# A change to a kernel

A Trainium2 kernel in raw Bass. Each change is traced through the code before it is run; then its result is given, and at the end why.

## The inputs

From the reference program:

~~~python
D_MODEL = 1024
BATCH = 1
SEQ = 512
DEPTH = 1
CHUNK = 64
D_MIX = D_MODEL
HEAD_DIM = 64
ATT_WIDTH = 3 * D_MIX // 8
ATT_HEADS = ATT_WIDTH // HEAD_DIM
ATT_PAST_CHUNKS = 8
ATT_BAND = (ATT_PAST_CHUNKS + 1) * CHUNK
REL_CLIP = 128
ML_WIDTH = 3 * D_MIX // 8
ML_HEADS = ML_WIDTH // HEAD_DIM
CONV_WIDTH = 4
GLA_WIDTH = D_MIX - ATT_WIDTH - ML_WIDTH
GLA_HEADS = 4
GLA_DV = GLA_WIDTH // GLA_HEADS
GLA_DK = GLA_DV // 2
GLA_KW = GLA_HEADS * GLA_DK
GLA_RANK = 16
GLA_TAU = 16.0
IN_SPLITS = (ATT_WIDTH, ATT_WIDTH, ATT_WIDTH, ATT_WIDTH,
             ML_WIDTH, ML_WIDTH, ML_WIDTH, ML_WIDTH, ML_HEADS, ML_HEADS, ML_WIDTH,
             GLA_KW, GLA_KW, GLA_WIDTH, GLA_RANK, GLA_WIDTH)
D_IN = sum(IN_SPLITS)
EPS = 1e-6
NEG = -1e30
DEPTH_2 = 2
MEM_LEN = 256
N_MIXERS = 3
N_MIX_HEADS = 12
MIX_WIDTH = N_MIX_HEADS * HEAD_DIM
N_MEM_HEADS = 4
MEM_WIDTH = N_MEM_HEADS * HEAD_DIM
OUT_WIDTH = MIX_WIDTH + MEM_WIDTH
Q_BLOCK = 128
MLA_Q_RANK = 256
MLA_KV_RANK = 128
def setup_inputs(seed=0):
    out = dict(first_inputs(seed))
    for name, value in second_inputs(seed + 1).items():
        if name != "x":
            out[name + "_2"] = value
    return out
def setup_inputs(seed=0):
    import zlib
    import numpy as np
    out = dict(_drawn_inputs(seed))
    spreads = {}
    factors = {'b_alpha': 3.353,
     'rel_bias': 8.0,
     'mem_norm_2': 8.0,
     'mem_q_gain_2': 8.0,
     'mem_k_gain_2': 8.0,
     'fox_q_gain_2': 3.997,
     'fox_k_gain_2': 4.813,
     'mla_qa_norm_2': 8.0,
     'mla_kva_norm_2': 5.508,
     'mla_q_gain_2': 8.0,
     'mla_k_gain_2': 8.0,
     'ffn_conv_b_2': 5.606}
    for name, (base, spread) in spreads.items():
        noise = np.random.default_rng([zlib.crc32(name.encode()), seed]).standard_normal(out[name].shape)
        drawn = base * np.exp(spread * noise) if base else spread * noise
        out[name] = jnp.asarray(drawn.astype(out[name].dtype))
    for name, factor in factors.items():
        out[name] = (out[name] * factor).astype(out[name].dtype)
    return out
~~~

## The kernel

This version passes the check below. Parts that the changes do not touch are left out, as marked.

~~~python
from contextlib import ExitStack
import numpy as np
import concourse.bass as bass
from concourse import mybir
F32 = mybir.dt.float32
F32R = mybir.dt.float32r
BF16 = mybir.dt.bfloat16
I32 = mybir.dt.int32
ALU = mybir.AluOpType
ACT = mybir.ActivationFunctionType
AX = mybir.AxisListType.X
P = 128
T = 512
D = 1024
# ... lines 15 to 18 left out
def plan_chunks():
    out = []
    def fm(key, name, l, kt, c0, cols):
        for c in range(c0, c0 + cols, P):
            out.append((key, name, l, 0, kt, c, P))
    def tm(key, name, l, c0, cols, step=384):
        for c in range(c0, c0 + cols, step):
            n = min(step, c0 + cols - c)
            for half in range(2):
                out.append((key, name, l, half * 512, 4, c, n))
    fm("memk", "w_mem_kv_2", None, 8, 0, 256)
# ... lines 30 to 46 stand in the diff
        for half in range(2):
            for ct in range(11):
                c = (11 * half + ct) * P
                fm("up", "ffn_w_up_2", l, 8, c, P)
                fm("up", "ffn_w_up_2", l, 8, FF + c, P)
            for m in range(8):
                out.append(("down", "ffn_w_down_2", l, half * 1408, 11, m * P, P))
    fm("ff", "fox_w_in_2", 0, 8, 2304, 128)
    fm("fm", "fox_w_in_2", 0, 8, 2316, 256)
    fm("fqk", "fox_w_in_2", 0, 8, 0, 1536)
    tm("fv", "fox_w_in_2", 0, 1536, 768)
    tail(0)
    fm("ql", "mla_w_in_2", 0, 8, 0, 256)
    fm("kvl", "mla_w_in_2", 0, 8, 256, 128)
# ... lines 61 to 68 left out
def _vecs():
    at = 0
# ... lines 71 to 82 left out
        self.eng, self.used, self.val = eng, False, 0
# ... lines 84 to 89 left out
    def op(self, eng, fn, deps):
        h = Handle(eng)
        flat = list(self.held[eng])
        self.held[eng] = []
        stack = list(deps)
        while stack:
            d = stack.pop()
            if d is None:
                continue
            if isinstance(d, (list, tuple)) and not (len(d) == 3 and d[0] == "dma"):
                stack.extend(d)
                continue
            if isinstance(d, Handle):
                d.used = True
            flat.append(d)
        if eng == "pool" and self.q[eng]:
            self.q[eng][-1][2].used = True
            flat.append(self.q[eng][-1][2])
        self.q[eng].append((fn, flat, h))
        self.end[eng] = h
        return h
# ... lines 111 to 130 left out
        for fn, deps, h in self.q[eng]:
# ... lines 132 to 145 left out
        self.t, self.free = t, []
    def take(self):
        f, self.free = self.free, None
        assert f is not None, "slot in use"
        return f
    def done(self, *hs):
        self.free = list(hs)
# ... lines 153 to 155 left out
    def take(self):
        s = self.s[self.i % len(self.s)]
        self.i += 1
        return s, s.take()
def build(nc, d, out):
# ... lines 161 to 165 left out
    def sbuf(name, shape, dt=F32, scope=None):
        return (scope or ctx).enter_context(nc.sbuf_tensor(name, shape, dt))
    sems = {e: sem("s_" + e) for e in Queues.ENG}
    def mm(o, lhsT, rhs, start, stop, *deps):
        XTRA[0] += lhsT.dtype == F32
        return q.op("pe", lambda e: e.matmul(o, lhsT, rhs, start=start, stop=stop), deps)
    def mmx(o, lhsT, rhs, start, stop, *deps):
        return q.op("pe", lambda e: e.matmul(o, lhsT, rhs, start=start, stop=stop, skip_group_check=True), deps)
    def tr(o, i, ident, *deps):
        return q.op("pe", lambda e: e.transpose(o, i, ident), deps)
    def act(o, i, f, *deps, bias=0.0, scale=1.0, acc=None):
        if acc is None:
            return q.op("act", lambda e: e.activation(o, i, f, bias=bias, scale=scale), deps)
        return q.op("act", lambda e: e.activation(o, i, f, bias=bias, scale=scale, accum_out=acc), deps)
    def acopy(o, i, *deps):
        return q.op("act", lambda e: e.copy(o, i), deps)
    def tt(o, a, b, op, *deps, eng="dve"):
        return q.op(eng, lambda e: e.tensor_tensor(o, a, b, op), deps)
    def ts(o, a, s1, s2, op0, op1, *deps, eng="dve"):
        if op1 is None:
            return q.op(eng, lambda e: e.tensor_scalar(o, a, s1, None, op0), deps)
        return q.op(eng, lambda e: e.tensor_scalar(o, a, s1, s2, op0, op1), deps)
    def stt(o, a, s, b, op0, op1, *deps, eng="dve"):
        return q.op(eng, lambda e: e.scalar_tensor_tensor(out=o, in0=a, scalar=s, in1=b, op0=op0, op1=op1), deps)
    def cp(o, i, *deps, eng="dve"):
        return q.op(eng, lambda e: e.tensor_copy(o, i), deps)
    def recip(o, i, *deps):
        return q.op("dve", lambda e: e.reciprocal(o, i), deps)
    def red(o, i, op, *deps, negate=None):
        return q.op("dve", lambda e: e.tensor_reduce(o, i, AX, op, negate=negate), deps)
# ... lines 196 to 201 left out
    def dma(o, i, s, *deps):
        n = dcount[id(s)] = dcount.get(id(s), 0) + 16
        q.op("sp", lambda e: e.dma_start(o, i).then_inc(s, 16), deps)
        return ("dma", s, n)
    def table(name):
        end = q.end.get("act")
        q.op("act", lambda e: e.preload_act_table_set(name), ())
        if end is not None:
            q.end["act"] = end
    MUL, ADD, SUB, MAX, MIN = ALU.mult, ALU.add, ALU.subtract, ALU.max, ALU.min
    banks = [Slot(ctx.enter_context(nc.psum_tensor(f"bank{i}", [P, 512], F32))) for i in range(8)]
    RA = Ring(banks[0:7])
    stat = banks[7]
    RS, RT, RO = Ring(banks[0:4]), Ring(banks[4:6]), Ring(banks[6:8])
    ident = sbuf("ident", [P, P])
    identb = sbuf("identb", [P, P], BF16)
    maskb = sbuf("maskb", [P, P], BF16)
    ones = sbuf("ones", [P, P])
# ... lines 220 to 222 left out
    small = sbuf("small", [P, 256])
# ... lines 224 to 226 left out
    RST, RHI, RLO = Ring(stage), Ring(whi), Ring(wlo)
    hhi = sbuf("hhi", [P, 8, T], F32R)
    hlo = sbuf("hlo", [P, 8, T], F32R)
    xT = sbuf("xT", [P, 8, T])
    tmp = Ring([Slot(sbuf(f"tmp{i}", [P, T])) for i in range(5)])
# ... lines 232 to 238 left out
    s_stage = [sem(f"s_w{i}") for i in range(3)]
    s_x, s_c, s_m, s_u = sem("s_x"), sem("s_c"), sem("s_m"), sem("s_u")
    s_out = [sem("s_out0"), sem("s_out1")]
    def col(name, i=0, n=P):
        a = VECS[name][0] + i
        return vc[0:n, a:a + 1]
# ... lines 245 to 250 stand in the diff
    l_vc = dma(vc[:], d["vecs"], s_c)
    l_fb = dma(fb[:], d["fox_b_f_2"].rearrange("a n -> n a"), s_c)
    l_c = l_fb
    offs, at = [], 0
    for (_, _, _, _, kt, _, n) in chunks:
        offs.append(at)
        at += P * kt * n
    class W:
        pass
    state = {"next": 0, "loaded": 0, "split": 0}
    staged, ready = {}, {}
    def load(i):
        _, _, _, _, kt, _, n = chunks[i]
        w = kt * n
        s, free = RST.take()
        k = (RST.i - 1) % 3
        src = d["wts"][offs[i]:offs[i] + P * w].rearrange("(p w) -> p w", p=P)
        staged[i] = (s, dma(s.t[:, 0:w], src, s_stage[k], free))
    def split(i):
        _, _, _, _, kt, _, n = chunks[i]
        w = kt * n
        s, l = staged.pop(i)
        hi, f1 = RHI.take()
        lo, f2 = RLO.take()
# ... lines 275 to 278 left out
        o.hi = hi.t[:, 0:w].rearrange("p (k n) -> p k n", k=kt)
        o.lo = lo.t[:, 0:w].rearrange("p (k n) -> p k n", k=kt)
        o.rdy = b
        o.done = lambda h: (hi.done(h), lo.done(h))
        ready[i] = o
    def ahead(i):
        while True:
            n = state["split"]
            if state["loaded"] < min(len(chunks), n + 3):
                load(state["loaded"])
                state["loaded"] += 1
            elif n < len(chunks) and n <= i + 2 and RHI.s[RHI.i % len(RHI.s)].free is not None:
                split(n)
                state["split"] += 1
            else:
                return
    def weights(key):
        i = state["next"]
        state["next"] += 1
        assert chunks[i][0] == key, (chunks[i], key)
        ahead(i)
        return ready.pop(i)
# ... lines 301 to 303 left out
    c0 = mset(ident[:], 0.0)
    c_id = sel(ident[:], [[-1, P]], ALU.not_equal, 1.0, 0, 1, c0)
# ... lines 306 to 309 left out
    c_1 = mset(ones[:], 1.0)
# ... lines 311 to 313 left out
    c_e = mset(epsc[:], EPS)
    C = [c_id, c_idb, c_mk, c_1, c4, c5, c_e]
    def mm3(o, lh, ll, rh, rl, start, stop, *deps):
        mm(o, lh, rh, start, False, *deps)
        mm(o, lh, rl, False, False)
# ... lines 319 to 331 stand in the diff
    early = []
    def fm_first(keys, xh, xl, kt, n, dep, ring=None):
        w2 = [weights(key) for key in keys]
        bs = [(ring or RA).take() for _ in w2]
        for k in range(kt):
            for w, (b, free) in zip(w2, bs):
                h = mm3(b.t[:, 0:n], w.hi[:, k, :], w.lo[:, k, :], xh[:, k, 0:n], xl[:, k, 0:n],
                        k == 0, k == kt - 1, w.rdy, free, at(dep, k))
# ... lines 340 to 356 stand in the diff
        flip[0] += 1
        return acopy(o, i, *deps) if flip[0] % 2 else cp(o, i, *deps)
    def split_bank(b, h, hi, lo, scale=None):
        n = hi.shape[-1]
        if scale is None:
            a = acopy(hi, b.t[:, 0:n], h)
            z = tt(lo, b.t[:, 0:n], hi.bitcast(F32), SUB, a)
        else:
            a = act(hi, b.t[:, 0:n], ACT.Identity, h, scale=scale)
            z = stt(lo, b.t[:, 0:n], scale, hi.bitcast(F32), MUL, SUB, a)
        b.done(z)
        return z
    def rstd_of(o, i, n, *deps):
        a = act(o, i, ACT.Ln, *deps, scale=1.0 / n, bias=epsc[0:i.shape[0], :])
        return act(o, o, ACT.Exp, a, scale=-0.5)
    def token_rms(src, tiles, at, *deps):
        t, free = tmp.take()
        t2, free2 = tmp.take()
        sc = small[:, at:at + 2 * tiles]
        last = None
        for c in range(tiles):
            for hf in range(2):
                last = act((t, t2)[hf].t[:], src[:, c, hf * 512:(hf + 1) * 512], ACT.Square, *deps, free, free2, last,
                           acc=sc[:, 2 * c + hf:2 * c + hf + 1])
        t.done(last)
        t2.done(last)
        a = tt(small[:, at + 16:at + 16 + tiles], small[:, at:at + 2 * tiles:2], small[:, at + 1:at + 2 * tiles:2], ADD, last)
        return rstd_of(small[:, at + 16:at + 16 + tiles], small[:, at + 16:at + 16 + tiles], D, a), at + 16
    def transpose_tokens(src, tiles, ready_, dst, kts=range(8)):
        r = []
# ... lines 387 to 393 stand in the diff
    r, at_ = token_rms(memt, 2, 160, l_mem, C)
    for c in range(2):
        r2 = ts(memt[:, c, :], memt[:, c, :], small[:, at_ + c:at_ + c + 1], None, MUL, None, r, l_c)
    mh = hhi[:].rearrange("p a b -> p (a b)")[:, 0:2048].rearrange("p (k n) -> p k n", k=8)
    ml = hlo[:].rearrange("p a b -> p (a b)")[:, 0:2048].rearrange("p (k n) -> p k n", k=8)
    mr = transpose_tokens(memt, 2, r2, lambda kt, b, h: split_bank(b, h, mh[:, kt, :], ml[:, kt, :], col("mem_norm", kt)))
    r, at_ = token_rms(xt, 4, 0, l_x, C)
    for c in range(4):
        xr2 = ts(yt[:, c, :], xt[:, c, :], small[:, at_ + c:at_ + c + 1], None, MUL, None, r)
    for m in range(2):
        b, h = fm_tile("memk", mh, ml, 8, 256, mr)
        t, free = tmp.take()
        a = act(t.t[:, 0:256], b.t[:, 0:256], ACT.Square, h, free)
        b2, free = RA.take()
        g = mm(b2.t[:, 0:256], blk[:], t.t[:, 0:256], True, True, a, free, C)
        t2, free = tmp.take()
# ... lines 410 to 428 left out
    def attention(name, heads, dst, post=None, side=None):
# ... lines 430 to 432 left out
        biased = any(h.bias for h in heads)
# ... lines 434 to 437 left out
        S, PR, PT, O = {}, {}, {}, {}
# ... lines 439 to 457 left out
        def soft(t):
# ... lines 459 to 462 left out
            if heads[h].bias:
                s_, f2 = st.take()
                ba, bh = heads[h].bias(i, n)
                z = q.op("dve", lambda e: e.tensor_tensor_reduce(s_.t[:, 0:n], b.t[:, 0:n], ba, 1.0, -3e38, ADD,
                                                                 MAX, m), (g, bh, f2))
                b.done(z)
                z = ts(m, m, -1.0, None, MUL, None, z)
                a = act(p_.t[:, 0:n], s_.t[:, 0:n], ACT.Exp, z, free, bias=m, acc=rs[:, h, i:i + 1])
                s_.done(a)
            else:
                z = red(m, b.t[:, 0:n], MAX, g, negate=True)
                a = act(p_.t[:, 0:n], b.t[:, 0:n], ACT.Exp, z, free, bias=m, acc=rs[:, h, i:i + 1])
                b.done(a)
            PR[t] = (p_, a, n)
        def turn(t):
            p_, a, n = PR.pop(t)
            b, free = RT.take()
            for j in range(n // P):
# ... lines 481 to 487 stand in the diff
            h, i = items[t]
            s_, z, n = PT.pop(t)
            if t % 8 == 0:
                O[t // 8] = RO.take()
            b, free = O[t // 8]
            o = b.t[:, ((h % 2) * 4 + i) * 64:((h % 2) * 4 + i) * 64 + 64]
            for j in range(n // P):
                va, vh = heads[h].v(j)
                g = mm(o, s_.t[:, j * P:(j + 1) * P], va, j == 0, j == n // P - 1, z, vh, free)
            s_.done(g)
            if t % 8 == 7:
                h0 = h - 1
                rr = rs[:, h0:h0 + 2, :]
                a = recip(rr, rr, g)
# ... lines 502 to 524 left out
    def sigmoid_den(o, i, *deps):
        a = act(o, i, ACT.Exp, *deps, scale=-1.0)
        return ts(o, o, 1.0, None, ADD, None, a)
    def log_sigmoid(o, i, rows, n, *deps):
        t, free = tmp.take()
        tt_ = t.t[0:rows, 0:n]
        a = act(tt_, i, ACT.Abs, *deps, free)
        a = act(tt_, tt_, ACT.Exp, a, scale=-1.0)
        a = act(tt_, tt_, ACT.Ln, a, bias=1.0)
        z = stt(o, i, 0.0, tt_, MIN, SUB, a)
        t.done(z)
        return z
    q.mark("att1 proj")
    s1 = ExitStack()
    aqT = sbuf("aqT", [P, 3, T], scope=s1)
# ... lines 540 to 546 stand in the diff
        src = d["rel_ext"][hh:hh + 1, 1:513]
        skew = bass.AP(tensor=src.tensor, offset=src.offset, ap=[[1, P], [1, 512]])
        l_u = dma(U[:, hh, :], skew, s_u, bar)
    u_ok = mset(U[0:64, :, 0:64], NEG, l_u)
    q_, k_ = [], []
    fm_first(("aq", "aq"), hhi, hlo, 8, T, hr)
    for m in range(3):
        b, h = fm_tile("aq", hhi, hlo, 8, T, hr)
        z = act(aqT[:, m, :], b.t[:], ACT.Identity, h, scale=0.125)
        b.done(z)
        q_.append(z)
    for m in range(3):
        b, h = fm_tile("ak", hhi, hlo, 8, T)
# ... lines 560 to 582 stand in the diff
        base = U[:, h, n - 1:n]
        return bass.AP(tensor=base.tensor, offset=base.offset, ap=[base.ap[0], [-1, n]]), u_ok
    q.mark("att1")
    def att_head(h):
# ... lines 587 to 594 stand in the diff
    q.barrier()
    sc.close()
    s1.close()
    q.mark("mlstm proj")
    s2 = ExitStack()
    cqk = sbuf("cqk", [P, 6, T], scope=s2)
    mva = sbuf("mva", [P, 4, 6, 65], scope=s2)
# ... lines 602 to 614 stand in the diff
    gml = sbuf("gml", [P, 384], scope=s2)
# ... lines 616 to 667 stand in the diff
    z = q.op("dve", lambda e: e.tensor_tensor_scan(Am[:], ones[0:6, 0:1].to_broadcast([6, T]), aj[:], 0.0, MUL, MAX), (z,))
# ... lines 669 to 674 stand in the diff
    for c in range(4):
        g = tr(b.t[:, 24 + c * 6:24 + c * 6 + 6], em[:, c * P:(c + 1) * P], ident[0:6, 0:6], z_e)
# ... lines 677 to 692 stand in the diff
    mden = sbuf("mden", [P, 6, 4], scope=s2)
    OFF = [0, 512, 896, 1152]
    HS = {}
    def ml_decay(h):
        ab, free = RT.take()
        ga_ = mm(ab.t[:], ident[0:6, h:h + 1].to_broadcast([6, P]), Am[:], True, True, z_A, free, C)
        s_, f2 = scs.take()
        lasts = []
        for J in range(4):
            n = T - J * P
            dt_, free = dts.take()
            a = act(dt_.t[:, 0:n], ab.t[:, J * P:T], ACT.Exp, ga_, c_ok, free, scale=-1.0, bias=acol[:, J, h:h + 1])
            pz = sel(dt_.t[:, 0:P], [[1, P]], ALU.is_ge, 0.0, 0, -1, a)
# ... lines 706 to 712 stand in the diff
        ab.done(a)
        HS[h] = (s_, lasts)
    def ml_out(h):
        s_, lasts = HS.pop(h)
        b, free = RO.take()
        for i in range(4):
            for J in range(i + 1):
                o = OFF[J] + (i - J) * P
                g = mm(b.t[:, i * 65:(i + 1) * 65], s_.t[:, o:o + P], mva[:, J, h, :], J == 0, J == i,
                       lasts[J], mv_[J], free)
        s_.done(g)
        ov = b.t[:, 0:260].rearrange("p (i n) -> p i n", i=4)
        a = act(mden[:, h, :].unsqueeze(2), ov[:, :, 64:65], ACT.Abs, g)
        z = tt(mden[:, h, :].unsqueeze(2), mden[:, h, :].unsqueeze(2), ecol[:, :, h:h + 1], MAX, a, c_ok)
        z = recip(mden[:, h, :], mden[:, h, :], z)
# ... lines 728 to 766 stand in the diff
    ggn = sbuf("ggn", [P, 256], scope=s3)
    hg = sbuf("hg", [P, 4, 4, 64], scope=s3)
    nref = sbuf("nref", [P, 3], scope=s3)
# ... lines 770 to 776 stand in the diff
    mk_ = []
    for li in range(7):
        s = 64 >> li
        nb = P // (2 * s)
        v4 = msk[:, li, :].rearrange("p (a b s) -> p a b s", a=nb, b=2)[:, :, 1, :]
        z = mset(v4, 1.0, z0)
# ... lines 783 to 805 stand in the diff
            LV[li] = (gk, gq, zk, zq, None, None)
            return
        t, free = tmp.take()
        (k2, f1), (q2, f2) = kl.take(), ql.take()
        if li < 7:
            s = 64 >> li
            nb = T // (2 * s)
            bv = bT[:].rearrange("p (a s) -> p a s", s=2 * s)
            tv = t.t[:].rearrange("p (a s) -> p a s", s=2 * s)
            z = tt(tv, bv, bv[:, :, s - 1:s].to_broadcast([P, nb, 2 * s]), SUB, zb, free)
            a = act(t.t[:], t.t[:], ACT.Abs, z)
            a = act(t.t[:], t.t[:], ACT.Exp, a, scale=-1.0)
            zk2 = tt(k2.t[:], gk[:], t.t[:], MUL, a, zk, f1)
            zq2 = tt(q2.t[:], gq[:], t.t[:], MUL, a, zq, f2, eng="pool")
        else:
            J = li - 8
            n = (3 - J) * P
            e_ = bT[:, J * P + 127:J * P + 128]
# ... lines 824 to 831 stand in the diff
    level(9)
    gv_ = []
    for c, (b, h) in enumerate(tm_group("gv", hhi, hlo, 4, 256)):
# ... lines 835 to 851 stand in the diff
    for at_i, li in enumerate(order):
        K_, Q_, zk2, zq2, k2, q2 = LV.pop(li)
        bs = []
        for h in range(4):
            b, free = RA.take()
            hp = slice(32 * h, 32 * h + 32)
            if li >= 8:
                n = (11 - li) * P
                g = mm(b.t[:, 0:n], K_[hp, 0:P], Q_[hp, 0:n], True, True, zk2, zq2, free)
            else:
                for c in range(4):
                    g = mm(b.t[:, c * P:(c + 1) * P], K_[hp, c * P:(c + 1) * P], Q_[hp, c * P:(c + 1) * P], True,
                           True, zk2, zq2, free)
            bs.append((b, g))
        if k2 is not None:
            k2.done(g)
            q2.done(g)
        if at_i + 2 < len(order):
            level(order[at_i + 2])
        for h, (b, g) in enumerate(bs):
            if li >= 8:
                z = evac(AX_[li - 8][:, h, :], b.t[:, 0:n], g)
                ax_[li - 8, h] = z
            else:
                mb = (msk[:, li, :] if li < 7 else ident[:]).bitcast(I32).unsqueeze(1).to_broadcast([P, 4, P])
                bv4 = b.t[:].rearrange("p (c n) -> p c n", c=4)
                z = q.op("dve", lambda e, h=h, mb=mb, bv4=bv4: e.copy_predicated(ATT[:, :, h, :], mb, bv4),
# ... lines 879 to 888 stand in the diff
            for J in range(i):
# ... lines 890 to 903 stand in the diff
    stats = {"pend": []}
    def stat_begin():
        stats["b"], stats["free"] = stat, stat.take()
        stats["n"] = 0
    def stat_add(k, dep):
        t, f2 = tmp.take()
        stats["pend"].append((t, act(t.t[:], xT[:, k, :], ACT.Square, dep, f2)))
    def stat_sum():
        for t, a in stats["pend"]:
            stats["g"] = mm(stat.t[:], ones[:], t.t[:], stats["n"] == 0, stats["n"] == 7, a, stats["free"])
            stats["n"] += 1
            t.done(stats["g"])
        stats["pend"] = []
    def fm_norm(gname, g0):
# ... lines 918 to 920 left out
        rb, f2 = hold.take()
        a = rstd_of(rb.t[:], stat.t[:], D, stats["g"], f2)
        stat.done(a)
        out_ = []
        for k in range(8):
            t, f2 = tmp.take()
            z0_ = stt(t.t[:], xT[:, k, :], col(gname, g0 + k), rb.t[:], MUL, MUL, a, f2, xlast["h"][k])
            a2 = acopy(hhi[:, k, :], t.t[:], z0_)
            z = tt(hlo[:, k, :], t.t[:], hhi[:, k, :].bitcast(F32), SUB, a2, eng="pool" if k % 2 else "dve")
            t.done(z)
            out_.append(z)
        rb.done(z0_)
        return out_
    q.mark("out1")
# ... lines 935 to 947 stand in the diff
            a = act(t.t[:, 0:n], xt[:, c, g0:g0 + n], ACT.Square, z, free, zs_, acc=sqs[:, c, gi:gi + 1])
            t.done(a)
            rs_.append(a)
# ... lines 951 to 958 stand in the diff
        b.done(z)
        stat_sum()
        stat_add(kt, z)
        xz.append(z)
        return z
    stat_begin()
    ahead(state["next"])
    transpose_tokens(xt, 4, r2, to_x)
# ... lines 967 to 970 left out
    mscope.close()
    def head_normed(key, dst, gcol, dep=None, gdep=None):
        b, h = fm_tile(key, hhi, hlo, 8, T, dep)
        t, free = tmp.take()
        a = act(t.t[:], b.t[:], ACT.Square, h, free)
        yield None
        b2, free = RA.take()
        g = mm(b2.t[:], blk[:], t.t[:], True, True, a, free)
        t.done(g)
        t2, free = tmp.take()
# ... lines 981 to 993 left out
        out_, before = [], None
# ... lines 995 to 1002 left out
    def turned_outputs(l, scope):
        yr = Ring([Slot(sbuf(f"y{l}_{i}", [P, 4, P], scope=scope)) for i in range(2)])
        res, used = [None] * 8, {}
        def dst(g):
            s_, free = yr.take()
            used[g] = s_
            return lambda i: s_.t[:, i, :].rearrange("p (h n) -> p h n", h=2), free
        def post(g0, z):
            kt = (g0 + 6) % 8
# ... lines 1012 to 1029 left out
    def ffn(l, final, extra=None):
# ... lines 1031 to 1049 left out
        def gate(ct, tg, zg, tv, zv):
# ... lines 1051 to 1054 left out
            a2 = acopy(ahi[:, ct, :], tg.t[:], z, dlast)
# ... lines 1056 to 1059 left out
        def put_out(m, z):
            b, free = RA.take()
            for c in range(4):
                g2 = tr(b.t[:, c * P:(c + 1) * P], xT[:, m, c * P:(c + 1) * P], ident[:], z, free)
# ... lines 1064 to 1070 left out
        for half_ in range(2):
            fin = []
            behind = None
            for ct in range(11):
# ... lines 1075 to 1078 left out
                tg, zg = conv(b, h, ch)
# ... lines 1080 to 1082 left out
                tv, zv = conv(b, h, 22 + ch)
# ... lines 1084 to 1169 left out
    yr, dst, post = turned_outputs(0, L0)
# ... lines 1171 to 1180 left out
        kk = sbuf("kk", [P, 4, 16], scope=fs)
# ... lines 1182 to 1225 left out
    zg = ts(gq96[:, 0:1], gq96[:, 0:1], 96 ** -0.5, None, MUL, None, l_q)
    def latent(tiles, key, n, gname, base, dep=None):
        bs = []
        b2, f2 = RO.take()
# ... lines 1230 to 1236 left out
        rb, free = hold.take()
# ... lines 1238 to 1240 left out
        for m in range(tiles):
# ... lines 1242 to 1244 left out
            a2 = acopy(lhi[:, base + m, :], t.t[:], z)
# ... lines 1246 to 1254 left out
    b, free = RA.take()
# ... lines 1256 to 1258 left out
    t, free = tmp.take()
    z = cp(t.t[0:32, :], b.t[0:32, :], g, free)
    b.done(z)
    b, free = RA.take()
# ... lines 1263 to 1274 left out
        return tt(x2, t4[2], t4[3], ADD, z3_, z4_, z5_, eng=eng)
# ... lines 1276 to 1279 left out
    GR = {}
    def mla_group(j, ring):
# ... lines 1282 to 1286 left out
        def begin():
            s_ = grp[j % 2]
# ... lines 1289 to 1336 left out
        def scale(x, rr):
# ... lines 1338 to 1359 left out
    def mla_start(h):
# ... lines 1361 to 1363 left out
        s_, nz = GR[h // 4][0:2]
        outs = []
        for src, ring, gi in ((s_.t[0], qh_r, 0), (s_.t[1], kh_r, 1)):
# ... lines 1367 to 1369 left out
            o_, f2 = ring.take()
# ... lines 1371 to 1379 left out
    yr, dst, post = turned_outputs(1, L1)
# ... lines 1381 to 1402 left out
        def _(e):
            q.emit("pool", e, sems)
        @block.tensor
        def _(e):
            q.emit("pe", e, sems)
# ... lines 1408 to 1413 stand in the diff
        parts.append(w[k0:k0 + kt * P, c0:c0 + n].reshape(kt, P, n).transpose(1, 0, 2).reshape(-1))
    vec = np.zeros((P, NVEC), np.float32)
    def put(name, m):
        c, n = VECS[name]
        vec[:, c:c + n] = m
    put("norm_g", a["norm_g"][0].reshape(8, P).T)
    put("conv_w", a["conv_w"][0].reshape(4, 6, P).transpose(2, 1, 0).reshape(P, 24))
# ... lines 1421 to 1425 left out
    put("b_alpha", a["b_alpha"].reshape(1, P).T)
    put("fq", np.tile(a["fox_q_gain_2"][0], 2)[:, None])
# ... lines 1428 to 1451 left out
~~~

## The check

Each version is built for the chip and then run in the instruction-level simulator with its race detector on. The run must end, and the outputs must be finite and agree with the reference within bounds. A version can fail by a data race, a semaphore race, a deadlock, NaN or inf, wrong values, a read of memory that it has not written, or a refusal by the build. The simulator fills memory that was never written with NaN and refuses most reads of bytes that still belong to an earlier tile.

## Change 1, to the kernel above

~~~diff
--- before.py
+++ after.py
@@ -30,17 +30,16 @@
     tm("memv", "w_mem_kv_2", None, 256, 256)
     fm("aq", "w_in", 0, 8, 0, 384)
     fm("ak", "w_in", 0, 8, 384, 384)
+    tm("ag", "w_in", 0, 1152, 384)
     tm("av", "w_in", 0, 768, 384)
-    tm("ag", "w_in", 0, 1152, 384)
+    out.append(("gate", "gates", None, 0, 8, 0, 48))
+    tm("mo", "w_in", 0, 2688, 384)
     fm("mqk", "w_in", 0, 8, 1536, 768)
+    tm("mg", "w_in", 0, 3084, 384)
     tm("mv", "w_in", 0, 2304, 384)
-    tm("mo", "w_in", 0, 2688, 384)
-    fm("gate", "w_in", 0, 8, 3072, 128)
-    tm("mg", "w_in", 0, 3084, 384)
-    fm("ga", "w_in", 0, 8, 3980, 128)
+    tm("gg", "w_in", 0, 3996, 256)
     fm("gqk", "w_in", 0, 8, 3468, 256)
     tm("gv", "w_in", 0, 3724, 256)
-    tm("gg", "w_in", 0, 3996, 256)
     tm("wo1", "w_out", 0, 0, 1024)
     def tail(l):
         fm("wo", "w_out_2", l, 8, 0, 1024)
@@ -245,6 +244,7 @@
     mscope = ExitStack()
     xt = sbuf("xt", [P, 4, D], scope=mscope)
     yt = xT[:].rearrange("p a b -> p (a b)").rearrange("p (c n) -> p c n", c=4)
+    bT = sbuf("bT", [P, T], scope=mscope)
     iscope = ExitStack()
     memt = sbuf("memt", [P, 2, D], scope=iscope)
     l_mem = dma(memt[:], d["mem_2"].rearrange("a (c p) n -> p (a c) n", p=P), s_m)
@@ -319,13 +319,13 @@
         return mm(o, ll, rh, False, stop)
     def at(dep, k):
         return dep[k] if isinstance(dep, list) else dep
-    def fm_tile(key, xh, xl, kt, n, dep=None, ring=None):
+    def fm_tile(key, xh, xl, kt, n, dep=None, ring=None, rows=P):
         if early:
             return early.pop(0)
         w = weights(key)
         b, free = (ring or RA).take()
         for k in range(kt):
-            h = mm3(b.t[:, 0:n], w.hi[:, k, :], w.lo[:, k, :], xh[:, k, 0:n], xl[:, k, 0:n],
+            h = mm3(b.t[0:rows, 0:n], w.hi[:, k, :], w.lo[:, k, :], xh[:, k, 0:n], xl[:, k, 0:n],
                     k == 0, k == kt - 1, w.rdy, free, at(dep, k))
         w.done(h)
         return b, h
@@ -340,17 +340,24 @@
                 if k == kt - 1:
                     w.done(h)
                     early.append((b, h))
-    def tm_group(key, xh, xl, tiles, cols, dep=None):
-        w2 = [weights(key), weights(key)]
+    def tm_group(key, xh, xl, tiles, cols, dep=None, mid=None):
+        w, bs = weights(key), []
         for c in range(tiles):
             b, free = RA.take()
-            for kk in range(8):
-                w = w2[kk // 4]
-                g = mm3(b.t[:, 0:cols], xh[:, kk, c * P:(c + 1) * P], xl[:, kk, c * P:(c + 1) * P],
-                        w.hi[:, kk % 4, :], w.lo[:, kk % 4, :], kk == 0, kk == 7, w.rdy, free, at(dep, kk))
+            bs.append(b)
+            for k in range(4):
+                g = mm3(b.t[:, 0:cols], xh[:, k, c * P:(c + 1) * P], xl[:, k, c * P:(c + 1) * P],
+                        w.hi[:, k, :], w.lo[:, k, :], k == 0, False, w.rdy, free, at(dep, k))
+        w.done(g)
+        if mid:
+            mid()
+        w = weights(key)
+        for c, b in enumerate(bs):
+            for k in range(4):
+                g = mm3(b.t[:, 0:cols], xh[:, k + 4, c * P:(c + 1) * P], xl[:, k + 4, c * P:(c + 1) * P],
+                        w.hi[:, k, :], w.lo[:, k, :], False, k == 3, w.rdy, at(dep, k + 4))
             if c == tiles - 1:
-                w2[0].done(g)
-                w2[1].done(g)
+                w.done(g)
             yield b, g
     flip = [0]
     def evac(o, i, *deps):
@@ -387,7 +394,7 @@
         for kt in kts:
             b, free = RA.take()
             for c in range(tiles):
-                h = tr(b.t[:, c * P:(c + 1) * P], src[:, c, kt * P:(kt + 1) * P], ident[:], ready_, free, C)
+                h = tr(b.t[:, c * P:(c + 1) * P], src[:, c, kt * P:(kt + 1) * P], ident[:], at(ready_, kt), free, C)
             r.append(dst(kt, b, h))
         return r
     q.mark("mem kv")
@@ -481,7 +488,7 @@
                 g = tr(b.t[:, j * P:(j + 1) * P], p_.t[:, j * P:(j + 1) * P], ident[:], a, free)
             p_.done(g)
             s_, f2 = pt.take()
-            z = cp(s_.t[:, 0:n], b.t[:, 0:n], g, f2)
+            z = (acopy if biased else cp)(s_.t[:, 0:n], b.t[:, 0:n], g, f2)
             b.done(z)
             PT[t] = (s_, z, n)
         def pv(t):
@@ -540,7 +547,6 @@
     akT = sbuf("akT", [P, 3, T], scope=s1)
     av = sbuf("av", [P, 4, 384], scope=s1)
     ag = sbuf("ag", [P, 4, 384], scope=s1)
-    ge = sbuf("ge", [P, 4, 384], scope=s1)
     U = sbuf("U", [P, 6, 512], scope=s1)
     bar = q.last()
     for hh in range(6):
@@ -560,23 +566,18 @@
         z = cp(akT[:, m, :], b.t[:], h)
         b.done(z)
         k_.append(z)
+    table("silu_and_others")
+    g_ok = []
+    for c, (b, h) in enumerate(tm_group("ag", hhi, hlo, 4, 384)):
+        a = act(ag[:, c, :], b.t[:, 0:384], ACT.Silu, h)
+        b.done(a)
+        g_ok.append(a)
+    table("natural_log_exp_and_others")
     v_ = []
     for c, (b, h) in enumerate(tm_group("av", hhi, hlo, 4, 384)):
         z = evac(av[:, c, :], b.t[:, 0:384], h)
         b.done(z)
         v_.append(z)
-    for c, (b, h) in enumerate(tm_group("ag", hhi, hlo, 4, 384)):
-        a = act(ge[:, c, :], b.t[:, 0:384], ACT.Exp, h, scale=-1.0)
-        z = cp(ag[:, c, :], b.t[:, 0:384], a)
-        b.done(z)
-    ag_last = [a, z]
-    def gate_part(c):
-        def go():
-            z = ts(ge[:, c], ge[:, c], 1.0, None, ADD, None, ag_last, eng="pool")
-            z = recip(ge[:, c], ge[:, c], z)
-            g_ok.append(tt(ag[:, c], ag[:, c], ge[:, c], MUL, z, eng="pool"))
-        return go
-    g_ok = []
     def half(h):
         return slice(64 * (h % 2), 64 * (h % 2) + 64)
     def u_bias(h, i, n):
@@ -587,8 +588,7 @@
         return Head(lambda i: (aqT[half(h), h // 2, i * P:(i + 1) * P], q_[h // 2]),
                     lambda n: (akT[half(h), h // 2, 0:n], k_[h // 2]),
                     lambda j: (av[:, j, h * 64:(h + 1) * 64], v_[j]),
-                    lambda i: P * (i + 1), bias=lambda i, n: u_bias(h, i, n),
-                    prep=gate_part(h - 1) if 1 <= h <= 4 else None)
+                    lambda i: P * (i + 1), bias=lambda i, n: u_bias(h, i, n))
     sc, fin = attention("att", [att_head(h) for h in range(6)],
                         lambda g: (lambda i: yt[:, i, g * P:(g + 1) * P].rearrange("p (h n) -> p h n", h=2), None))
     ya = tt(yt[:, :, 0:384], yt[:, :, 0:384], ag[:], MUL, fin, g_ok)
@@ -602,13 +602,14 @@
     mo = sbuf("mo", [P, 4, 384], scope=s2)
     mg = sbuf("mg", [P, 4, 384], scope=s2)
     hm = sbuf("hm", [P, 4, 6, 64], scope=s2)
-    gts = sbuf("gts", [12, T], scope=s2)
+    gts = sbuf("gts", [48, T], scope=s2)
+    wal = sbuf("wal", [48, P], scope=s2)
     fr = sbuf("fr", [6, T], scope=s2)
     lf = fr
     FF_ = sbuf("Fsum", [6, T], scope=s2)
     aj = sbuf("aj", [6, T], scope=s2)
     Am = sbuf("Am", [6, T], scope=s2)
-    em = sbuf("em", [6, T], scope=s2)
+    em = FF_
     bg = sbuf("bg", [12, 1], scope=s2)
     acol = sbuf("acol", [P, 4, 6], scope=s2)
     ecol = sbuf("ecol", [P, 4, 6], scope=s2)
@@ -616,52 +617,33 @@
     bar = q.last()
     l_g = dma(bg[:], d["b_gates"].rearrange("a n -> n a"), s_u, bar)
     l_g = dma(gml[:], d["ml_norm_g"][0:1, :].to_broadcast([P, 384]), s_u, bar)
+    l_g = dma(wal[32:48, :], d["w_alpha"].rearrange("a r n -> (a r) n"), s_u, bar)
     o6 = c_1
     onesv = mset(mva[:, :, :, 64:65], 1.0)
-    cq_, late = [], []
-    for m in range(6):
-        b, h = fm_tile("mqk", hhi, hlo, 8, T)
+    b, h = fm_tile("gate", hhi, hlo, 8, T, rows=48)
+    a = act(gts[0:12, :], b.t[0:12, :], ACT.Identity, h, l_g, bias=bg[:, 0:1])
+    a_ga = acopy(gts[32:48, :], b.t[32:48, :], h)
+    b.done(a_ga)
+    mo_ = []
+    def gate_rows():
+        b, free = RA.take()
+        g = mm(b.t[0:6, :], ident[0:12, 6:12], gts[0:12, :], True, True, a, free, C)
+        b2, free = RA.take()
+        g2 = mm(b2.t[:], wal[32:48, :], gts[32:48, :], True, True, a_ga, free, l_g)
+        z = acopy(fr[:], b.t[0:6, :], g)
+        b.done(z)
         t, free = tmp.take()
-        x_ = t.t
-        a = act(x_[:], b.t[:], ACT.Identity, h, free, l_c, scale=col("conv_w", 4 * m + 3))
-        z = a
-        for s in range(1, 4):
-            z = stt(x_[:, s:T], b.t[:, 0:T - s], col("conv_w", 4 * m + 3 - s), x_[:, s:T], MUL, ADD, z)
-        b.done(z)
-        t2, free = tmp.take()
-        a = act(t2.t[:], x_[:], ACT.Exp, z, free, scale=-1.0)
-        z = ts(t2.t[:], t2.t[:], 1.0, None, ADD, None, a, eng="pool")
-        def finish(m=m, x_=x_, t=t, t2=t2, z=z):
-            z = recip(t2.t[:], t2.t[:], z)
-            if m < 3:
-                z = tt(cqk[:, m, :], x_[:], t2.t[:], MUL, z, eng="pool")
-            else:
-                z = stt(cqk[:, m, :], x_[:], 0.125, t2.t[:], MUL, MUL, z)
-            t.done(z)
-            t2.done(z)
-            cq_.append(z)
-        if late:
-            late.pop()()
-        late.append(finish)
-    late.pop()()
-    mv_ = []
-    for c, (b, h) in enumerate(tm_group("mv", hhi, hlo, 4, 384)):
-        z = evac(mva[:, c, :, 0:64], b.t[:, 0:384].rearrange("p (h n) -> p h n", h=6), h, onesv)
-        b.done(z)
-        mv_.append(z)
-    mo_ = []
-    for c, (b, h) in enumerate(tm_group("mo", hhi, hlo, 4, 384)):
-        z = sigmoid_den(mo[:, c, :], b.t[:, 0:384], h)
-        b.done(z)
-        mo_.append(z)
-    b, h = fm_tile("gate", hhi, hlo, 8, T)
-    a = act(gts[:], b.t[0:12, :], ACT.Identity, h, l_g, bias=bg[:, 0:1])
-    b.done(a)
-    b, free = RA.take()
-    g = mm(b.t[0:6, :], ident[0:12, 6:12], gts[:], True, True, a, free, C)
-    a = acopy(fr[:], b.t[0:6, :], g)
-    b.done(a)
-    z = log_sigmoid(lf[:], fr[:], 6, T, a)
+        z2 = act(t.t[:], b2.t[:], ACT.Identity, g2, free, l_c, bias=col("b_alpha"))
+        b2.done(z2)
+        pend.extend([z, t, z2])
+    pend = []
+    for c, (b, h) in enumerate(tm_group("mo", hhi, hlo, 4, 384, mid=gate_rows)):
+        a = act(mo[:, c, :], b.t[:, 0:384], ACT.Exp, h, scale=-1.0)
+        b.done(a)
+        mo_.append(ts(mo[:, c, :], mo[:, c, :], 1.0, None, ADD, None, a, eng="pool"))
+    z, t_al, z2 = pend
+    al_ = t_al.t[:]
+    z = log_sigmoid(lf[:], fr[:], 6, T, z)
     z = q.op("dve", lambda e: e.tensor_tensor_scan(FF_[:], ones[0:6, 0:1].to_broadcast([6, T]), lf[:], 0.0, MUL, ADD), (z, o6))
     z = tt(aj[:], gts[0:6, :], FF_[:], SUB, z)
     z_a = z
@@ -669,6 +651,29 @@
     z_A = z
     z = tt(em[:], FF_[:], Am[:], ADD, z)
     z_e = act(em[:], em[:], ACT.Exp, z, scale=-1.0)
+    z = log_sigmoid(al_, al_, P, T, z2)
+    z = ts(al_, al_, 1.0 / 16.0, None, MUL, None, z)
+    zb = q.op("dve", lambda e: e.tensor_tensor_scan(bT[:], ones[:, 0:1].to_broadcast([P, T]), al_, 0.0, MUL,
+                                                    ADD), (z, c_1))
+    t_al.done(zb)
+    table("silu_and_others")
+    cq_ = []
+    for m in range(6):
+        b, h = fm_tile("mqk", hhi, hlo, 8, T)
+        t, free = tmp.take()
+        x_ = t.t
+        z = act(x_[:], b.t[:], ACT.Identity, h, free, l_c, scale=col("conv_w", 4 * m + 3))
+        for s in range(1, 4):
+            z = stt(x_[:, s:T], b.t[:, 0:T - s], col("conv_w", 4 * m + 3 - s), x_[:, s:T], MUL, ADD, z)
+        b.done(z)
+        a = act(cqk[:, m, :], x_[:], ACT.Silu, z)
+        t.done(a)
+        cq_.append(a)
+    mg_ = []
+    for c, (b, h) in enumerate(tm_group("mg", hhi, hlo, 4, 384)):
+        a = act(mg[:, c, :], b.t[:, 0:384], ACT.Silu, h)
+        b.done(a)
+        mg_.append(tt(mg[:, c, :], mg[:, c, :], gml[:], MUL, a, l_g, eng="pool"))
     b, free = RA.take()
     for c in range(4):
         tr(b.t[:, c * 6:c * 6 + 6], aj[:, c * P:(c + 1) * P], ident[0:6, 0:6], z_a, free)
@@ -677,16 +682,12 @@
     z = cp(acol[:].rearrange("p a b -> p (a b)"), b.t[:, 0:24], g)
     c_ok = cp(ecol[:].rearrange("p a b -> p (a b)"), b.t[:, 24:48], g)
     b.done(c_ok)
-    mg_ = []
-    for c, (b, h) in enumerate(tm_group("mg", hhi, hlo, 4, 384)):
-        t, free = tmp.take()
-        z = sigmoid_den(t.t[:, 0:384], b.t[:, 0:384], h, free)
-        z = tt(mo[:, c, :], mo[:, c, :], t.t[:, 0:384], MUL, z, mo_[c])
-        t.done(z)
-        z = recip(mo[:, c, :], mo[:, c, :], z)
-        z = tt(mg[:, c, :], b.t[:, 0:384], mo[:, c, :], MUL, z)
+    table("natural_log_exp_and_others")
+    mv_ = []
+    for c, (b, h) in enumerate(tm_group("mv", hhi, hlo, 4, 384)):
+        z = evac(mva[:, c, :, 0:64], b.t[:, 0:384].rearrange("p (h n) -> p h n", h=6), h, onesv)
         b.done(z)
-        mg_.append(z)
+        mv_.append(z)
     q.mark("mlstm core")
     dts = Ring([Slot(sbuf(f"dt{i}", [P, T], scope=s2)) for i in range(3)])
     scs = Ring([Slot(sbuf(f"scm{i}", [P, 1280], scope=s2)) for i in range(2)])
@@ -706,7 +707,7 @@
             b, free = RS.take()
             g = mm(b.t[:, 0:n], cqk[half(h), 3 + h // 2, J * P:(J + 1) * P], cqk[half(h), h // 2, J * P:T],
                    True, True, cq_[h // 2], cq_[3 + h // 2], free)
-            z = tt(s_.t[:, OFF[J]:OFF[J] + n], b.t[:, 0:n], dt_.t[:, 0:n], MUL, g, pz, a, f2)
+            z = stt(s_.t[:, OFF[J]:OFF[J] + n], b.t[:, 0:n], 0.125, dt_.t[:, 0:n], MUL, MUL, g, pz, a, f2)
             b.done(z)
             dt_.done(z)
             lasts.append(z)
@@ -728,39 +729,46 @@
         z = tt(hm[:, :, h, :], ov[:, :, 0:64], mden[:, h, :].unsqueeze(2).to_broadcast([P, 4, 64]), MUL, z)
         b.done(z)
         return z
-    ml_ok = []
-    for h in range(7):
+    ml_ok, nrm, ym = [], {}, [ya]
+    def ml_norm(h):
+        x_ = hm[:, :, h, :]
+        r = small[:, 32 + 4 * h:36 + 4 * h]
+        t, free = tmp.take()
+        tv = t.t[:, 0:256].rearrange("p (i n) -> p i n", i=4)
+        a = act(tv, x_, ACT.Square, ml_ok[h], free)
+        mh_ = mo[:, :, h * 64:(h + 1) * 64]
+        zr = recip(mh_, mh_, mo_)
+        gh_ = mg[:, :, h * 64:(h + 1) * 64]
+        zg = tt(gh_, gh_, mh_, MUL, zr, mg_, eng="pool")
+        z = red(r, tv, ADD, a)
+        t.done(z)
+        nrm[h] = (rstd_of(r, r, 64, z), zg)
+    def ml_last(h):
+        x_ = hm[:, :, h, :]
+        a, zg = nrm[h]
+        z = tt(x_, x_, small[:, 32 + 4 * h:36 + 4 * h].unsqueeze(2).to_broadcast([P, 4, 64]), MUL, a)
+        ym.append(tt(yt[:, :, 384 + h * 64:448 + h * 64], x_, mg[:, :, h * 64:(h + 1) * 64], MUL, z, zg))
+    for h in range(9):
         if h < 6:
             ml_decay(h)
-        if h > 0:
+        if 1 <= h <= 6:
             ml_ok.append(ml_out(h - 1))
-    def head_norm(hv, sq, rows, groups, n, *deps):
-        a = act(sq, hv, ACT.Square, *deps)
-        z = red(rows, sq, ADD, a)
-        return rstd_of(rows, rows, n, z)
-    hv = hm[:].rearrange("p i h n -> p (i h) n")
-    sq = mo[:].rearrange("p i (h n) -> p (i h) n", h=6)
-    a = head_norm(hv, sq, small[:, 32:56], 24, 64, ml_ok, mg_)
-    z = tt(hv, hv, small[:, 32:56].unsqueeze(2).to_broadcast([P, 24, 64]), MUL, a)
-    gb = gml[:].unsqueeze(1).to_broadcast([P, 4, 384])
-    hf_ = hm[:].rearrange("p i h n -> p i (h n)")
-    z2 = tt(mg[:], mg[:], gb, MUL, mg_, l_g)
-    ym = [tt(yt[:, :, 384:768], hf_, mg[:], MUL, z, z2), ya]
+        if h == 6:
+            ahead(state["next"])
+        if 2 <= h <= 7:
+            ml_norm(h - 2)
+        if h >= 3:
+            ml_last(h - 3)
     q.barrier()
     s2.close()
     def turn_y(y, kts, *deps):
-        return transpose_tokens(y, 4, deps, lambda kt, b, h: split_bank(b, h, hhi[:, kt, :], hlo[:, kt, :]), kts)
+        return transpose_tokens(y, 4, tuple(deps), lambda kt, b, h: split_bank(b, h, hhi[:, kt, :], hlo[:, kt, :]), kts)
     q.mark("gla")
     s3 = ExitStack()
     gq = sbuf("gq", [P, T], scope=s3)
     gk = sbuf("gk", [P, T], scope=s3)
     gv = sbuf("gv", [P, 4, 256], scope=s3)
     gg = sbuf("gg", [P, 4, 256], scope=s3)
-    ge2 = sbuf("ge2", [P, 4, 256], scope=s3)
-    gaT = sbuf("gaT", [16, T], scope=s3)
-    wal = sbuf("wal", [16, P], scope=s3)
-    pre = sbuf("pre", [P, T], scope=s3)
-    bT = sbuf("bT", [P, T], scope=s3)
     ATT = sbuf("ATT", [P, 4, 4, P], scope=s3)
     AX_ = [sbuf(f"AX{J}", [P, 4, (3 - J) * P], scope=s3) for J in range(3)]
     msk = sbuf("msk", [P, 7, P], scope=s3)
@@ -770,7 +778,6 @@
     kl = Ring([Slot(sbuf(f"kl{i}", [P, T], scope=s3)) for i in range(2)])
     ql = Ring([Slot(sbuf(f"ql{i}", [P, T], scope=s3)) for i in range(2)])
     bar = q.last()
-    l_a = dma(wal[:], d["w_alpha"].rearrange("a r n -> (a r) n"), s_u, bar)
     l_a = dma(ggn[:], d["gla_norm_g"][0:1, :].to_broadcast([P, 256]), s_u, bar)
     z0 = mset(msk[:], 0.0)
     z1 = mset(ATT[:], 0.0)
@@ -783,23 +790,19 @@
         z = sel(v4, [[-2 * s, nb], [0, s]], ALU.is_ge, 0.0, 0, 1, z)
         z = sel(v4, [[2 * s, nb], [0, s]], ALU.is_ge, 0.0, s - 1, -1, z)
         mk_.append(z)
-    b, h = fm_tile("ga", hhi, hlo, 8, T)
-    a = acopy(gaT[:], b.t[0:16, :], h)
-    b.done(a)
+    table("silu_and_others")
+    gg_ok = []
+    for c, (b, h) in enumerate(tm_group("gg", hhi, hlo, 4, 256)):
+        a = act(gg[:, c, :], b.t[:, 0:256], ACT.Silu, h)
+        b.done(a)
+        gg_ok.append(tt(gg[:, c, :], gg[:, c, :], ggn[:], MUL, a, l_a, eng="pool"))
+    table("natural_log_exp_and_others")
     b, h = fm_tile("gqk", hhi, hlo, 8, T)
     zq = act(gq[:], b.t[:], ACT.Identity, h, scale=32 ** -0.5)
     b.done(zq)
-    b, free = RA.take()
-    g = mm(b.t[:], wal[:], gaT[:], True, True, a, free, l_a)
-    a = act(pre[:], b.t[:], ACT.Identity, g, l_c, bias=col("b_alpha"))
-    b.done(a)
     b, h = fm_tile("gqk", hhi, hlo, 8, T)
     zk = cp(gk[:], b.t[:], h)
     b.done(zk)
-    z = log_sigmoid(pre[:], pre[:], P, T, a)
-    z = ts(pre[:], pre[:], 1.0 / 16.0, None, MUL, None, z)
-    zb = q.op("dve", lambda e: e.tensor_tensor_scan(bT[:], ones[:, 0:1].to_broadcast([P, T]), pre[:], 0.0, MUL,
-                                                    ADD), (z, c_1))
     LV = {}
     def level(li):
         if li == 7:
@@ -824,8 +827,8 @@
             zr = ts(nref[:, J:J + 1], e_, -1.0, None, MUL, None, zb)
             a1 = act(t.t[:, 0:P], bT[:, J * P:(J + 1) * P], ACT.Exp, zb, free, scale=-1.0, bias=e_)
             a2 = act(t.t[:, P:T - J * P], bT[:, (J + 1) * P:T], ACT.Exp, zr, bias=nref[:, J:J + 1])
-            zk2 = tt(k2.t[:, 0:P], gk[:, J * P:(J + 1) * P], t.t[:, 0:P], MUL, a1, f1)
-            zq2 = tt(q2.t[:, 0:n], gq[:, (J + 1) * P:T], t.t[:, P:T - J * P], MUL, a2, f2)
+            zk2 = tt(k2.t[:, 0:P], gk[:, J * P:(J + 1) * P], t.t[:, 0:P], MUL, a1, f1, zk)
+            zq2 = tt(q2.t[:, 0:n], gq[:, (J + 1) * P:T], t.t[:, P:T - J * P], MUL, a2, f2, zq)
         t.done(zk2, zq2)
         LV[li] = (k2.t, q2.t, zk2, zq2, k2, q2)
     level(8)
@@ -835,17 +838,7 @@
         z = evac(gv[:, c, :], b.t[:, 0:256], h)
         b.done(z)
         gv_.append(z)
-    for c, (b, h) in enumerate(tm_group("gg", hhi, hlo, 4, 256)):
-        a = act(ge2[:, c, :], b.t[:, 0:256], ACT.Exp, h, scale=-1.0)
-        z = cp(gg[:, c, :], b.t[:, 0:256], a)
-        b.done(z)
-    gg_last = [a, z]
     yr = turn_y(yt, range(0, 6), ym)
-    def gg_gate():
-        z = ts(ge2[:], ge2[:], 1.0, None, ADD, None, gg_last, eng="pool")
-        z = recip(ge2[:], ge2[:], z)
-        z = tt(gg[:], gg[:], ge2[:], MUL, z, eng="pool")
-        return tt(gg[:], gg[:], ggn[:].unsqueeze(1).to_broadcast([P, 4, 256]), MUL, z, l_a, eng="pool")
     ax_ = {}
     prev = {h: z1 for h in range(4)}
     order = [8, 9, 10, 0, 1, 2, 3, 4, 5, 6, 7]
@@ -879,10 +872,12 @@
                          (g, mk_[li] if li < 7 else None, prev[h]))
                 prev[h] = z
             b.done(z)
-        if at_i == 4:
-            gg_ok = gg_gate()
-    gz = []
-    for i in range(4):
+    ahead(state["next"])
+    gn, yz = {}, []
+    def gla_last(i):
+        z = tt(hg[:, i], hg[:, i], small[:, 64 + 4 * i:68 + 4 * i].unsqueeze(2).to_broadcast([P, 4, 64]), MUL, gn[i])
+        yz.append(tt(yt[:, i, 768:1024], hg[:, i].rearrange("p h n -> p (h n)"), gg[:, i, :], MUL, z, gg_ok))
+    for at_i, i in enumerate((3, 2, 1, 0)):
         b, free = RA.take()
         for h in range(4):
             o = b.t[:, h * 64:(h + 1) * 64]
@@ -890,14 +885,17 @@
                 mm(o, AX_[J][:, h, (i - J - 1) * P:(i - J) * P], gv[:, J, h * 64:(h + 1) * 64], J == 0, False,
                    ax_[J, h], gv_[J], free)
             g = mm(o, ATT[:, i, h, :], gv[:, i, h * 64:(h + 1) * 64], i == 0, True, prev[h], gv_[i], free)
-        z = evac(hg[:, i, :, :], b.t[:, 0:256].rearrange("p (h n) -> p h n", h=4), g)
+        z = cp(hg[:, i, :, :], b.t[:, 0:256].rearrange("p (h n) -> p h n", h=4), g)
         b.done(z)
-        gz.append(z)
-    hv = hg[:].rearrange("p i h n -> p (i h) n")
-    sq = ge2[:].rearrange("p i (h n) -> p (i h) n", h=4)
-    a = head_norm(hv, sq, small[:, 64:80], 16, 64, gz, gg_ok)
-    z = tt(hv, hv, small[:, 64:80].unsqueeze(2).to_broadcast([P, 16, 64]), MUL, a)
-    yz = tt(yt[:, :, 768:1024], hg[:].rearrange("p i h n -> p i (h n)"), gg[:], MUL, z)
+        t, free = tmp.take()
+        r = small[:, 64 + 4 * i:68 + 4 * i]
+        a = act(t.t[:, 0:256], hg[:, i].rearrange("p h n -> p (h n)"), ACT.Square, z, free)
+        z = red(r, t.t[:, 0:256].rearrange("p (h n) -> p h n", h=4), ADD, a)
+        t.done(z)
+        gn[i] = rstd_of(r, r, 64, z)
+        if at_i:
+            gla_last(i + 1)
+    gla_last(0)
     q.barrier()
     s3.close()
     xlast = {"h": [None] * 8}
@@ -935,13 +933,13 @@
     s4 = ExitStack()
     fgr = sbuf("fgr", [P, D], scope=s4)
     l_f = dma(fgr[:], d["final_g"].rearrange("(a n) -> a n", a=1).to_broadcast([P, D]), s_u, q.last())
-    yr = yr + turn_y(yt, range(6, 8), yz)
+    turn_last = lambda: yr.extend(turn_y(yt, range(6, 8), yz))
     rs_ = []
     sqs = small[:, 96:112].rearrange("p (c g) -> p c g", c=4)
     zs_ = mset(sqs, 0.0, q.last())
     for gi, g0 in enumerate((0, 384, 768)):
         n = min(384, D - g0)
-        for c, (b, h) in enumerate(tm_group("wo1", hhi, hlo, 4, n, yr)):
+        for c, (b, h) in enumerate(tm_group("wo1", hhi, hlo, 4, n, yr, turn_last if gi == 0 else None)):
             z = tt(xt[:, c, g0:g0 + n], b.t[:, 0:n], xt[:, c, g0:g0 + n], ADD, h)
             b.done(z)
             t, free = tmp.take()
@@ -951,8 +949,12 @@
     z = red(small[:, 112:116], sqs, ADD, rs_)
     r = rstd_of(small[:, 112:116], small[:, 112:116], D, z)
     at_ = 112
-    for c in range(4):
-        r2 = stt(xt[:, c, :], xt[:, c, :], small[:, at_ + c:at_ + c + 1], fgr[:], MUL, MUL, r, l_f)
+    r2 = []
+    for o in range(0, D, 256):
+        for c in range(4):
+            xc = xt[:, c, o:o + 256]
+            z = stt(xc, xc, small[:, at_ + c:at_ + c + 1], fgr[:, o:o + 256], MUL, MUL, r, l_f)
+        r2 += [z, z]
     xz = []
     def to_x(kt, b, h):
         z = evac(xT[:, kt, :], b.t[:], h)
@@ -1408,6 +1410,8 @@
     ctx.close()
 def lay_out(inputs):
     a = {k: np.asarray(v) for k, v in inputs.items()}
+    a["gates"] = np.concatenate([a["w_in"][0][:, 3072:3084], np.zeros((D, 20), np.float32),
+                                 a["w_in"][0][:, 3980:3996]], axis=1)
     parts = []
     for _, name, l, k0, kt, c0, n in plan_chunks():
         w = a[name] if l is None else a[name][l]
~~~

### Trace

1. Hunks in order.
- `plan_chunks`: new chunk order, and a 48-column "gates" chunk.
- `bT` moves into `mscope` (2 KiB per partition).
- `fm_tile` gains `rows`. `tm_group` holds all its banks, uses one weight pair at a time, and calls `mid`.
- `transpose_tokens` indexes `ready_` by `kt`.
- `turn`: the copy goes to ACT for biased heads.
- Attention gate: Silu between two table loads; `ge` and `prep` are gone.
- mLSTM: `gts` and `wal` have 48 rows, `em = FF_`, `gate_rows` runs as `mid`, conv, gates and norm are rewritten, and 0.125 moves to the score product.
- GLA: Silu gate, bT computed earlier, output order 3,2,1,0, norm per tile.
- out1: `turn_last` as `mid`; `r2` becomes a list.
- `lay_out`: builds `gates`.

2. Does the chunk order match consumption? Code order: aq, ak, ag, av, gate, mo, six mqk, mg, mv, gg, two gqk, gv, wo1. The plan has the same order, with two halves per `tm` step. wo1 steps are 384, 384, 256, as `n = min(384, D - g0)`. The assert in `weights` holds.

3. Is the `gates` chunk right? Offsets: 4*384 + 4*384 = 3072, two gate groups of 6 end at 3084, +384 = 3468, +256 = 3724, +256 = 3980, +16 = 3996. Columns are 12 + 20 + 16 = 48, so the low-rank part lands at 32..47. `w = 8*48 = 384` fits a stage, and `[P, 8, 48]` as lhsT gives `b.t[0:48, ...]`. Unpacking `(key, name, l, k0, kt, c0, n)` fits `("gate","gates",None,0,8,0,48)`.

4. `tm_group` slots: first half takes four of the seven RA banks. `mid=gate_rows` takes two more, six in all. `turn_last` takes two (kt 6, 7), again six. `take` never meets an unreleased bank in these calls. The next groups find them released: `b.done` follows each yield.

5. Do split accumulation groups lose their bits? Per bank, `k == 0` starts and the second half passes `False`. Between them only other banks see a start or a transpose. The Trainium skill (PSUM page) clears bits over the output's own bank, so the partial sum stays. The last matmul carries `k == 3` as stop. The second half gives no `free`, but the bank is already held by this group.

6. Weights: the first pair is released by `w.done(g)` after 4 tiles times 4 k, before the second `weights(key)`. Only one pair is held, fewer than before. `ahead` stops when the next ring slot is not free, so no assertion fires.

7. `gate_rows` closure: it reads `a` and `a_ga` from `build`. It runs on the first `next`, before the loop rebinds `a`. So `a` is the Identity that wrote `gts[0:12]`. `pend` is bound before the generator starts. `b`, `free`, `z`, `t` are local. Afterwards `z, t_al, z2 = pend` has three items.

8. Operand legality: `wal[32:48]` and `gts[32:48]` both start at partition 32 with 16 rows. `b.t[32:48]` to `gts[32:48]` keeps a quadrant start. Rows 12..31 of gts are unwritten, but no printed line reads them. The two small matmuls use different row tiles; do they share a bank? `b` and `b2` are separate takes, so the row-tile collision does not arise. `wal` comes by DMA on `s_u`, the third in a row, and `l_g` counts all three; the consumers of the three wait for that total.

9. Bank release by `a_ga` alone: `a` reads the bank earlier on ACT. The PSUM and TensorE pages of the Trainium skill call ACT strict FIFO, and `a_ga` is the later increment on that engine's counter. The next writer is thereby behind both reads.

10. `em = FF_`: FF_ is read for aj, then Am is scanned from aj, then `tt(em, FF_, Am)` is elementwise in place, then Exp. No later line wants the old FF_. The transposes read em with `z_e`.

11. bT: `al_` is written by ACT (z2), log_sigmoid works in place with its own tmp slot, the scan writes bT, and `t_al.done(zb)` frees the slot. The scan lambda reads `al_` and `bT` late; neither name is rebound in printed lines. bT sits in `mscope`, closed only after out1, while GLA reads it with `zb`.

12. Table sets. After the attention gate the ln/exp set returns before soft. mo's Exp and both log_sigmoids precede the second silu load; conv and mg use only Identity and Silu. The ln/exp set is back before `ml_decay`. In GLA it is back before `level(8)`. `table` restores `q.end["act"]`. The body of the set is not printed, and the Trainium skill names cheap functions as filler in every set.

13. mLSTM values: scores were k*0.125; now `stt(..., 0.125, dt_, MUL, MUL)`. The gate was raw/((1+e^-mo)(1+e^-mg))*gml; now silu(mg)*gml*recip(1+e^-mo). Equal.

14. The loop `range(9)`. h=0: decay 0. h=2: out 1, norm 0, with `ml_ok` holding 2 entries. h=6: out 5, norm 4, last 3. h=7: norm 5 uses `ml_ok[5]`. h=8: last 5. Every nrm entry precedes its use. `recip` on a mo slice waits for all of `mo_`; pool multiplies the mg slice after `zr, mg_`; `ml_last` waits for `zg`. Slices of different heads are disjoint. `small` 32..55 matches the earlier range.

15. GLA outputs: i=3 norm; i=2 norm then `gla_last(3)`; i=1 then 2; i=0 then 1; finally 0. Rows 64..79 of small do not overlap 96..115. `yz` has four handles; `gg_ok` is waited on. Each level now names zk and zq.

16. `turn_last` extends the same list object passed as `dep`. First half reads yr[0..3]; before the second half it has 8 entries, so `at(dep, k + 4)` reaches 7. `hhi[:, 6:8]` is overwritten only after PE transposes queued behind the last gv matmuls that read it. The tuple in `turn_y` keeps `at` from indexing the deps.

17. `r2` receives two entries per 256 columns, eight in total, each the c=3 operation on the same FIFO engine. kt 7 reads columns 896..1023, covered by entry 7. The memory call passes a Handle, unaffected. The call for x is in left-out lines.

18. Space: s1 loses 6 KiB; s3 loses ge2, pre, gaT and wal, with bT moved. s2 gains bT 2048 + wal 512 and loses em 2048, net 512 bytes. Several fixed buffers are left out, so no total can be formed. `Head` without `prep` depends on a default in left-out lines.

19. Weighing: no printed line is seen to yield a race or a stale read, and none yields a cycle, since each dependency names an earlier operation. The riskiest new access is the second half of wo1 reading `hhi[:, 6:8]`, closed by `yr.extend(...)` ahead of `at(dep, k + 4)`. Leftover doubt lies in 512 bytes of s2 space, the Silu set and Head's default. The forecast is a pass.

Verdict before the run: it passes the check (chance of passing: 82 in 100).

### Result

The version passed the check.

## Why change 1 passed

A near version failed with a data race:

~~~text
RaceCondition: Single-core race (core 0)
READ(gk) without proper synchronization with prior op WRITE(gk) which is DVE instruction #250, but this READ is only synchronized with DVE instructions through #247.
Prior Instruction I-3234 : DVE TensorCopy wait:S[s_pe]>=177 out=[dt.float32@gk_set:[[512, 128], [1, 512]]] in=[dt.float32@bank0_set:[[512, 128], [1, 512]]]  update:S[s_dve]++1
Current Instruction I-3237 : DVE TensorTensor wait:S[s_act]>=216 out=[dt.float32@kl0_set:[[512, 128], [1, 128]]] in=[dt.float32@gk_set:[[512, 128], [1, 128]], dt.float32@tmp2_set:[[512, 128], [1, 128]]] op=AluOpType.mult  update:S[s_dve]++1
~~~

From that version to this one:

~~~diff
--- before.py
+++ after.py
@@ -828,6 +828,6 @@
             a1 = act(t.t[:, 0:P], bT[:, J * P:(J + 1) * P], ACT.Exp, zb, free, scale=-1.0, bias=e_)
             a2 = act(t.t[:, P:T - J * P], bT[:, (J + 1) * P:T], ACT.Exp, zr, bias=nref[:, J:J + 1])
-            zk2 = tt(k2.t[:, 0:P], gk[:, J * P:(J + 1) * P], t.t[:, 0:P], MUL, a1, f1)
-            zq2 = tt(q2.t[:, 0:n], gq[:, (J + 1) * P:T], t.t[:, P:T - J * P], MUL, a2, f2)
+            zk2 = tt(k2.t[:, 0:P], gk[:, J * P:(J + 1) * P], t.t[:, 0:P], MUL, a1, f1, zk)
+            zq2 = tt(q2.t[:, 0:n], gq[:, (J + 1) * P:T], t.t[:, P:T - J * P], MUL, a2, f2, zq)
         t.done(zk2, zq2)
         LV[li] = (k2.t, q2.t, zk2, zq2, k2, q2)
~~~

The rule comes from the message. DVE's read of `gk` needs a wait that covers the DVE copy that wrote it; queue order does not count.

The easiest place to break was `level(8)`, the first reader of `gk` after `zk = cp(gk[:], b.t[:], h)`. In the starting kernel, the scan that yields `zb` stood after that copy on DVE. `a1` waited on `zb`, so the wait on `a1` also covered the copy. The change computes `bT` before the mLSTM core, so `zb` now precedes the copy and says nothing about `gk`.

The near version's product waited only on `a1, f1`. The message shows it: I-3237 has only `S[s_act]>=216`, reads `gk`, and is synchronized with DVE through #247, while I-3234 writes `gk` as #250. The passing line adds `zk`, which names that copy directly.

The added `zq` covers `gq`, written earlier on ACT than `a2`. The wait on `a2` likely covers it already (not run alone).

The vector engine page also says that DRAIN does not make a same-engine read-after-write safe. Its measured stale cases went away with one intervening DVE op, and `zr` stands between here. Harm on a chip from the near version is therefore unclear (not run).

The trace in hindsight. The forecast was right. Step 15 met the deciding lines, "Each level now names zk and zq", but did not say why: `zb` had moved ahead of the copy into `gk`, so waiting on `a1` no longer covered it. Step 11 followed `bT` and saw no lost cover for `gk`. Step 19 ranked the `hhi[:, 6:8]` access riskiest, though the near version broke on `gk`. The pass settles the doubts of step 18 for the checker: the 512 bytes in s2 fit, and `Head` builds without `prep`. That step, and the x call in step 17, rested on left-out lines.

To carry over. When a producer such as `zb` is moved earlier, list the other writes on its engine that a wait on it used to cover, and check that each reader of those buffers, the same engine's included, still has a wait or an explicit drain that covers the writer.
